# A change to a kernel

A Trainium2 kernel in raw Bass. Each change is traced through the code before it is run; then its result is given, and at the end why.

## The inputs

From the reference program:

~~~python
D_MODEL = 2048
BATCH = 1
SEQ = 512
DEPTH = 1
DEC_BATCH = 8
DEC_SEQ = 8
PAST_LEN = 4096
PAGE_SIZE = 128
N_META = 16
MIX_WIDTH = D_MODEL
GDN_HEAD_DIM = 128
GDN_HEADS = (MIX_WIDTH // 2) // GDN_HEAD_DIM
GDN_KEY_W = GDN_HEADS * GDN_HEAD_DIM
GDN_VAL_W = GDN_HEADS * GDN_HEAD_DIM
HG_HEAD_DIM = 128
HG_EXPAND = 128
HG_HEADS = (MIX_WIDTH - GDN_VAL_W) // HG_HEAD_DIM
HG_KEY_W = HG_HEADS * HG_EXPAND
HG_VAL_W = HG_HEADS * HG_HEAD_DIM
CONV_W = 4
CHUNK = 64
D_FF = 4 * D_MODEL
EPS = 1e-6
SPLIT_SIZES = (GDN_KEY_W, GDN_KEY_W, GDN_VAL_W, GDN_VAL_W, GDN_HEADS, GDN_HEADS,
               HG_KEY_W, HG_KEY_W, HG_VAL_W, HG_VAL_W)
N_IN = 2 * GDN_KEY_W + 2 * GDN_VAL_W + 2 * GDN_HEADS + 2 * HG_KEY_W + 2 * HG_VAL_W
kernel_name = "hymba_gdn_hgrn2_decoder_step"
_drawn_inputs = setup_inputs
def setup_inputs(seed: int = 0) -> dict:
    key = jax.random.key(seed)
    ks = jax.random.split(key, 20)
    f32 = jnp.float32
    nrm = lambda k, shape, s: jax.random.normal(k, shape, f32) * s
    dt = jnp.exp(jax.random.uniform(ks[9], (DEPTH, GDN_HEADS), f32)
                 * (math.log(0.1) - math.log(0.001)) + math.log(0.001))
    return {
        "x_prompt": nrm(ks[0], (BATCH, SEQ, D_MODEL), 1.0),
        "x_sample": nrm(ks[1], (DEC_BATCH, DEC_SEQ, D_MODEL), 1.0),
        "state_gdn_conv": nrm(ks[2], (DEPTH, DEC_BATCH, CONV_W - 1, 3 * GDN_KEY_W), 1.0),
        "state_gdn": nrm(ks[3], (DEPTH, DEC_BATCH, GDN_HEADS, GDN_HEAD_DIM, GDN_HEAD_DIM), 0.1),
        "state_hgrn": nrm(ks[4], (DEPTH, DEC_BATCH, HG_HEADS, HG_EXPAND, HG_HEAD_DIM), 0.5),
        "meta_tokens": nrm(ks[5], (N_META, D_MODEL), 1.0),
        "norm1_w": 1.0 + nrm(ks[6], (DEPTH, D_MODEL), 0.02),
        "w_in": nrm(ks[7], (DEPTH, D_MODEL, N_IN), D_MODEL ** -0.5),
        "conv_w": nrm(ks[8], (DEPTH, CONV_W, 3 * GDN_KEY_W), 0.5),
        "a_log": jnp.log(jax.random.uniform(ks[10], (DEPTH, GDN_HEADS), f32, 1.0, 16.0)),
        "dt_bias": dt + jnp.log(-jnp.expm1(-dt)),
        "gdn_norm_w": 1.0 + nrm(ks[11], (DEPTH, GDN_HEAD_DIM), 0.02),
        "hgrn_lb": nrm(ks[12], (DEPTH, HG_KEY_W), 0.1),
        "hgrn_norm_w": 1.0 + nrm(ks[13], (DEPTH, HG_HEAD_DIM), 0.02),
        "w_out": nrm(ks[14], (DEPTH, MIX_WIDTH, D_MODEL), MIX_WIDTH ** -0.5),
        "norm2_w": 1.0 + nrm(ks[15], (DEPTH, D_MODEL), 0.02),
        "w_up": nrm(ks[16], (DEPTH, D_MODEL, D_FF), D_MODEL ** -0.5),
        "w_down": nrm(ks[17], (DEPTH, D_FF, D_MODEL), D_FF ** -0.5),
        "final_norm_w": 1.0 + nrm(ks[18], (D_MODEL,), 0.02),
    }
def setup_inputs(seed=0):
    import zlib
    import numpy as np
    out = dict(_drawn_inputs(seed))
    spreads = {}
    factors = {'gdn_norm_w': 6.81, 'hgrn_norm_w': 6.804, 'norm2_w': 3.26, 'final_norm_w': 2.834}
    for name, (base, spread) in spreads.items():
        noise = np.random.default_rng([zlib.crc32(name.encode()), seed]).standard_normal(out[name].shape)
        drawn = base * np.exp(spread * noise) if base else spread * noise
        out[name] = __import__('jax').numpy.asarray(drawn.astype(out[name].dtype))
    for name, factor in factors.items():
        out[name] = (out[name] * factor).astype(out[name].dtype)
    return out
~~~

## The kernel

This version passes the check below. Parts that the changes do not touch are left out, as marked.

~~~python
from contextlib import ExitStack
import concourse.bass as bass
from concourse import mybir
F32 = mybir.dt.float32
F32R = mybir.dt.float32r
U8 = mybir.dt.uint8
ALU = mybir.AluOpType
ACT = mybir.ActivationFunctionType
AX = mybir.AxisListType
P = 128
D = 2048
KT = D // P
SB, ST = 8, 8
NS, NM, NP_ = SB * ST, 16, 512
T0 = NS + NM
N = T0 + NP_
HALF = N // 2
NW = 5
HEADS = 8
# ... lines 20 to 23 left out
TAPS = 4
PRE = TAPS - 1
USEQ = PRE + ST
UP0 = SB * USEQ
UW = UP0 + PRE + NM + NP_
CW = UW - PRE
UK = 8
# ... lines 31 to 33 left out
LEVELS = [1, 2, 4, 8, 16, 32, 64]
TN = N - NM
TH = TN // 2
KP = KT // 2
FORMS = 7
UP_PAIRS = DFF // P // 2
CHUNKS = UP_PAIRS // KP
PAIRS = UP_PAIRS + CHUNKS * KP
# ... lines 42 to 47 left out
MIX_GROUPS = [(0, 4), (4, 7), (8, 12), (12, 15)]
# ... lines 49 to 53 left out
EARLY = 8
# ... lines 55 to 84 left out
def w0(c):
# ... lines 86 to 92 stand in the diff
        eng.wait_ge(steps.sem, h * steps.n + i)
# ... lines 94 to 96 left out
        self.sem, self.names, self.n = sem, list(names), len(names)
        self.next = 0
        assert len(set(self.names)) == self.n
    def done(self, ins, name):
        assert self.names[self.next % self.n] == name, (self.names[self.next % self.n], name)
        self.next += 1
        ins.then_inc(self.sem, 1)
    def wait(self, eng, name, h):
        eng.wait_ge(self.sem, h * self.n + (self.names.index(name) + 1))
def spread(stages, first, last):
    n = len(stages)
# ... lines 108 to 116 stand in the diff
START_PE = ["conv_rows", "vec_rows"] + [f"turn{k}" for k in range(KT)] + ["rstd", "cols"]
# ... lines 118 to 139 stand in the diff
def hymba_kernel(nc, io):
    ctx = ExitStack()
    with ctx:
        def sb(name, shape, dt=F32, stack=ctx):
            return stack.enter_context(nc.sbuf_tensor(name, shape, dt))
        def sem(name):
# ... lines 146 to 151 stand in the diff
            y = sb("y", [P, NW, D], stack=s)
# ... lines 153 to 159 left out
        ident = sb("ident", [P, P])
        ones = sb("ones", [P, P])
# ... lines 162 to 178 left out
        with ExitStack() as s:
            tmp = sb("tmp", [P, 12200], stack=s)
# ... lines 181 to 188 stand in the diff
            b_rows = sb("b_rows", [16, N], stack=s)
            b_col = sb("b_col", [P, NW, 16], stack=s)
            e_col = sb("e_col", [P, NW, 16], stack=s)
            lb = sb("lb", [P, HEADS], stack=s)
# ... lines 193 to 206 stand in the diff
        def at(*shape):
# ... lines 208 to 216 left out
        qkv = at(3, N)
        rs = at(2, N)
        aT, qkd, xl, tm, tT = (at(NW, P) for _ in range(5))
        pc = at(NW, 64)
        vbt = at(4, P)
        kdt = at(NW, P)
        r0T, r, vn = at(P), at(P), at(P)
        sc = at(2, P)
        decay = tm
# ... lines 226 to 235 stand in the diff
        hvx = at(SB + 1, P)
        heb, hkd, h_arg, hkk, hqe = (at(N) for _ in range(5))
        hqq = at(HALF)
        hvt, hkdt, ha, hsc = (at(NW, P) for _ in range(4))
# ... lines 240 to 262 left out
                stage = sb("stage", [P, FORMS + 1, TH], stack=s2)
# ... lines 264 to 282 left out
        mx = ctx.enter_context(nc.psum_tensor("mx", [P, 4, 512], F32))
# ... lines 284 to 298 left out
            return first_sum if p == 0 and n < 3 else w_sum[:, 0 if n == 1 else 1]
# ... lines 300 to 305 stand in the diff
        s_unit = sem("unit_done")
# ... lines 307 to 312 left out
        s_hist = sem("history_loaded")
        s_hist_out = sem("history_stored")
# ... lines 315 to 357 left out
        gpe, gact, gdve, gpool = (Steps(sem("gdn_pe"), GDN_PE), Steps(sem("gdn_act"), GDN_ACT),
                                  Steps(sem("gdn_dve"), GDN_DVE), Steps(sem("gdn_pool"), GDN_POOL))
        hpe, hact, hdve = (Steps(sem("hg_pe"), HG_PE), Steps(sem("hg_act"), HG_ACT), Steps(sem("hg_dve"), HG_DVE))
# ... lines 361 to 364 left out
        cpe, cact, cdve = (Steps(sem("start_pe"), START_PE), Steps(sem("start_act"), START_ACT),
                           Steps(sem("start_dve"), START_DVE))
# ... lines 367 to 374 left out
        def _(sp):
# ... lines 376 to 505 left out
            for c in range(NW):
                rows = NS if c == 0 else P
# ... lines 508 to 514 left out
        def _(pool):
            step = [0]
            def built(ins):
                step[0] += 1
                ins.then_inc(s_mask, 1)
                pool.wait_ge(s_mask, step[0])
            def keep(ap, pattern, base, mult, op=ALU.is_ge, fill=0.0):
                built(pool.affine_select(out=ap, in_=ap, compare_op=op, fill=fill, base=base, pattern=pattern,
                                         channel_multiplier=mult))
            cw = io["conv_w"][0].rearrange("w (t p) -> (w t) p", p=P)
            pool.dma_start(conv_rows[:, :], cw).then_inc(s_small, 16)
            pool.dma_start(vec_rows[0:KT, :], io["norm1_w"][0].rearrange("(k p) -> k p", p=P)).then_inc(s_small, 16)
            pool.dma_start(vec_rows[KT:2 * KT, :], io["norm2_w"][0].rearrange("(k p) -> k p", p=P)).then_inc(s_small, 16)
            pool.dma_start(vec_rows[2 * KT:2 * KT + HEADS, :],
                           io["hgrn_lb"][0].rearrange("(k p) -> k p", p=P)).then_inc(s_small, 16)
            pool.dma_start(vec_rows[2 * KT + HEADS:2 * KT + HEADS + 1, :], io["gdn_norm_w"]).then_inc(s_small, 16)
            pool.dma_start(vec_rows[2 * KT + HEADS + 1:2 * KT + HEADS + 2, :], io["hgrn_norm_w"]).then_inc(s_small, 16)
            pool.dma_start(vec_rows[2 * KT + HEADS + 2:VEC_ROWS, :],
                           io["final_norm_w"].rearrange("(k p) -> k p", p=P)).then_inc(s_small, 16)
            built(pool.memset(ident[:, :], 0.0))
            keep(ident[:, :], [[-1, P]], 0, 1, ALU.not_equal, 1.0)
            built(pool.memset(ones[:, :], 1.0))
# ... lines 537 to 555 stand in the diff
            built(pool.memset(run[:, T0:N].rearrange("p (c t) -> p c t", c=4)[:, :, 0:1], 0.0))
# ... lines 557 to 569 left out
            for i, b in enumerate(LEVELS):
                right = masks[:, i, :].rearrange("p (n t b) -> p n t b", t=2, b=b)[:, :, 1, :]
# ... lines 572 to 593 left out
            def mixed(h, base):
                return (mix_dram[:, base + h, :] if isinstance(h, int)
# ... lines 596 to 602 stand in the diff
                else:
                    pool.wait_ge(s_spill[1], 32)
                settle(pool, pool_spare[:, 0:2], gset, "in", h)
                pool.dma_start(state[:, :, :], state_of("state_gdn", h)).then_inc(s_gst, 16)
# ... lines 607 to 610 left out
                pool.dma_start(hstate[:, :, :], state_of("state_hgrn", h)).then_inc(s_hst, 16)
# ... lines 612 to 619 stand in the diff
                        if not first:
                            gpe.wait(pool, "p64", h - 1)
# ... lines 622 to 628 left out
                pool.dma_start(state_of("gdn_sample", h), state[:, :, :]).then_inc(s_gst_out, 16)
# ... lines 630 to 637 left out
            def hg_side(h):
# ... lines 639 to 644 left out
                hdve.wait(pool, f"sc_{NW - 1}", h)
                settle(pool, pool_spare[:, 2:4], hset, "sc", h)
                pool.dma_start(state1_of("hgrn_prompt", h), hsc[:, NW - 1, :]).then_inc(s_hsc_out, 16)
                hdve.wait(pool, "y", h)
# ... lines 649 to 651 left out
                hdve.wait(pool, "sb", h)
                settle(pool, pool_spare[:, 2:4], hset, "sb", h)
# ... lines 654 to 659 stand in the diff
                gdn_in(h, False)
# ... lines 661 to 702 left out
        def win(ap, c, n=P):
            return ap[:, w0(c):w0(c) + n]
        def halves(ap):
            return ap[:, 0:N].rearrange("p (a n) -> p a n", a=2)
        def prompt(ap):
            return ap[:, T0:N].rearrange("p (c t) -> p c t", c=4)
        def level(ap, b):
            lo = 0 if b < 8 else NS if b == 8 else T0
            return ap[:, lo:N].rearrange("p (n t b) -> p n t b", t=2, b=b)
# ... lines 712 to 714 left out
        def ctok(c):
            return 0 if c == 0 else (T0 + P * (c - 1)) // 2
        def bank(i, a, n, rows=P):
            return mx[0:rows, i, a:a + n]
        def wins(i, n=NW, w=P):
            return mxf[:, 512 * i:512 * i + n * w].rearrange("p (c t) -> p c t", c=n)
        def sums(i):
            return mx[:, i:i + 2, 0:HALF]
        def pick(ap, h):
            return ap[:, h:h + 1] if isinstance(h, int) else ap[:, bass.ds(h, 1)]
        @block.tensor
        def _(pe):
# ... lines 727 to 786 left out
            def small_cols():
                cdve.wait(pe, "b", 0)
                cact.wait(pe, "e_exp", 0)
# ... lines 790 to 800 left out
# ... lines 801 to 812 stand in the diff
                    if not first:
                        hact.wait(pe, "oln", h - 1)
# ... lines 815 to 831 stand in the diff
                    gpe.done(ins, "scores")
# ... lines 833 to 835 left out
                elif stage == "turn_k":
# ... lines 837 to 846 stand in the diff
                    gpe.done(pe.transpose(bank(1, P, P), r0T, ident[:, :]), "turn_r0")
# ... lines 848 to 851 left out
                elif stage[0] == "p" and stage != "p64":
# ... lines 853 to 860 left out
                    for c in t_levels(b):
                        left = tm[:, c, :].rearrange("p (n t b) -> p n t b", t=2, b=b)[:, :, 0, :]
# ... lines 863 to 891 left out
                elif stage == "vn0":
                    W(gact, "t32")
                    W(gdve, "tt64")
# ... lines 895 to 905 stand in the diff
                    gpe.done(ins, "st0")
# ... lines 907 to 914 left out
                elif stage[:2] == "st":
                    c = int(stage[3:])
# ... lines 917 to 923 stand in the diff
# ... lines 924 to 926 left out
            def hg(stage, h, next_first):
# ... lines 928 to 933 left out
                elif stage == "turn_v":
                    gact.wait(pe, "oln", h)
# ... lines 936 to 953 left out
# ... lines 954 to 963 stand in the diff
                    W(hact, "eb")
# ... lines 965 to 982 left out
            def conv_in(h, first):
# ... lines 984 to 992 stand in the diff
# ... lines 993 to 1020 left out
            def out_tile(q):
                m, vs = (q, [q]) if q < 2 * EARLY else (q - EARLY, [2 * (q - EARLY), 2 * (q - EARLY) + 1])
                k0 = UK if EARLY <= q < 2 * EARLY else 0
# ... lines 1024 to 1125 left out
        def _(act):
# ... lines 1127 to 1143 left out
            def dump(n):
                q, c = n // NW, n % NW
                rows = T0 if c == 0 else P
# ... lines 1147 to 1166 left out
            def small():
# ... lines 1168 to 1174 left out
                cdve.wait(act, "clamp", 0)
                cact.done(A(bag1, bag1, ACT.Ln, bias=1.0), "b_ln")
                cact.wait(act, "b_ln", 0)
# ... lines 1178 to 1180 left out
                cact.wait(act, "s_exp", 0)
# ... lines 1182 to 1184 left out
            def gdn(stage, h, first):
# ... lines 1186 to 1195 stand in the diff
                    done(A(gate, conv, ACT.Exp, scale=-1.0), "exp")
                    W(gdve, "clamp")
# ... lines 1198 to 1223 stand in the diff
                elif stage == "turn_r0":
                    W(gpe, "turn_r0")
                    done(A(r, bank(1, P, P), ACT.Copy), "r0")
                elif stage == "t1":
# ... lines 1228 to 1236 left out
                elif stage[0] == "t" and stage[1:].isdigit():
                    W(gpe, stage)
                    c0 = 0 if int(stage[1:]) <= 8 else 1
                    done(A(tT[:, c0:, :], wins(2, NW - c0), ACT.Copy), stage)
# ... lines 1241 to 1268 stand in the diff
                done = hact.done
# ... lines 1270 to 1300 left out
                elif stage == "o":
                    W(hpe, "o0")
# ... lines 1303 to 1308 stand in the diff
                    W(hpe, "out")
# ... lines 1310 to 1312 left out
            def split_hi(n):
                k = K_ORDER[n]
                if k in (7, 15):
                    src = go if k == 7 else ho
                    (gdve if k == 7 else hdve).wait(act, "y", HEADS - 1)
                    A(h_hi[:, k, 0:NS], src[:, 0:NS], ACT.Copy)
                    A(h_hi[:, k, NS:TN], src[:, T0:N], ACT.Copy).then_inc(s_k_hi, 1)
                else:
                    g = [i for i, (k0, k1) in enumerate(MIX_GROUPS) if k0 <= k < k1][0]
                    act.wait_ge(s_mixin[g], 32)
                    A(h_hi[:, k, 0:TN], h_lo[:, k, 0:TN].bitcast(F32), ACT.Copy).then_inc(s_k_hi, 1)
            def head(h, first):
                for j in range(16):
                    hi_at(h, 16, 3 + j)
                    if j < 8:
                        for st, pos in HG_STAGES.items():
                            if pos // UK == j and not first:
# ... lines 1330 to 1335 stand in the diff
                                if st == "out" and h == HEADS - 1:
# ... lines 1337 to 1350 left out
            def square(m):
# ... lines 1352 to 1538 left out
        def _(dve):
            dve.memset(dve_spare[:, :], 0.0)
            TT, TS, STT = dve.tensor_tensor, dve.tensor_scalar, dve.scalar_tensor_tensor
# ... lines 1542 to 1613 left out
                cdve.done(dve.tensor_copy(e_col[:, :, :], bank(1, 0, 16 * NW).rearrange("p (c n) -> p c n", c=NW)), "cols")
# ... lines 1615 to 1625 left out
            def convolve(j, h):
                o = conv[:, j, :]
                for t in range(TAPS):
# ... lines 1629 to 1633 left out
                    if t == 0:
                        dve.wait_ge(s_evac, h * 8 + (2 + j))
                        gdve.wait(dve, "conv_in", h)
# ... lines 1637 to 1644 left out
            def gdn(stage, h, first):
                W = lambda steps, name: steps.wait(dve, name, h)
                done = gdve.done
# ... lines 1648 to 1655 stand in the diff
                    done(TS(gze, gze, BIG, None, ALU.min), "zclamp")
# ... lines 1657 to 1660 left out
                    done(TT(qkv[:, :, NS:N], conv[:, :, UP0:CW], gate[:, :, UP0:CW], ALU.mult), "qkv")
# ... lines 1662 to 1686 stand in the diff
                    done(TT(aT, wins(0), decay, ALU.mult), "at")
# ... lines 1688 to 1692 left out
                elif stage == "turn_k":
                    W(gpe, "turn_k")
                    e = e_col[:, :, h + HEADS:h + HEADS + 1] if isinstance(h, int) else e_col[:, :, bass.ds(h + HEADS, 1)]
# ... lines 1696 to 1702 stand in the diff
                    W(gpe, stage)
                    c0 = 0 if b <= 8 else 1
                    left = tm[:, c0:, :].rearrange("p c (n t b) -> p (c n) t b", t=2, b=b)[:, :, 0, :]
# ... lines 1706 to 1711 left out
                elif stage == "vn0":
                    W(gact, "vn0")
                    W(gpe, "scores")
# ... lines 1715 to 1723 stand in the diff
                    if not first:
                        dve.wait_ge(s_gsc_out, h * 16)
                    done(dve.tensor_copy(sc[:, 0, :], bank(2, 0, P)), "sc_0")
# ... lines 1727 to 1737 left out
                elif stage == "out":
# ... lines 1739 to 1742 left out
                    done(TT(go, go, gz[:, :], ALU.mult), "y")
# ... lines 1744 to 1753 stand in the diff
                o = level(h_arg, b)
                hact.wait(dve, f"e{b}", h)
# ... lines 1756 to 1762 stand in the diff
                b = LEVELS[i]
                W = lambda steps, name: steps.wait(dve, name, h)
# ... lines 1765 to 1770 stand in the diff
                    dve.copy_predicated(ha[NS:T0, 0, NS + 8:T0], pmask[NS:T0, i, m0:m0 + 8],
                                        mx[NS:T0, i % 2, m0:m0 + 8])
                right = ha[:, c0:, :].rearrange("p c (n t b) -> p (c n) t b", t=2, b=b)[:, :, 1, :]
# ... lines 1774 to 1776 left out
            def hg(stage, h, nxt):
# ... lines 1778 to 1814 left out
                    done(dve.tensor_copy(hkdt, wins(2)), "kdt")
# ... lines 1816 to 1818 left out
                    done(dve.tensor_copy(hsc[:, 0, :], bank(0, 0, P)), "sc_0")
# ... lines 1820 to 1847 left out
                elif stage == "out":
# ... lines 1849 to 1852 left out
# ... lines 1853 to 1871 stand in the diff
                h = h_hi[:, k, 0:TN].bitcast(F32)
                if k in (7, 15):
                    src = go if k == 7 else ho
                    TT(h_lo[:, k, 0:NS], src[:, 0:NS], h[:, 0:NS], ALU.subtract)
                    TT(h_lo[:, k, NS:TN], src[:, T0:N], h[:, NS:TN], ALU.subtract).then_inc(s_k_lo, 1)
                else:
                    TT(h_lo[:, k, 0:TN], h_lo[:, k, 0:TN].bitcast(F32), h, ALU.subtract).then_inc(s_k_lo, 1)
# ... lines 1879 to 2178 left out
    arrays, io = {}, {}
# ... lines 2180 to 2182 left out
        io[name] = nc.dram_tensor(f"in_{name}", a.shape, mybir.dt.from_np(a.dtype), kind="ExternalInput").ap()
    for name, shape in _OUTS:
        io[name] = nc.dram_tensor(f"out_{name}", shape, F32, kind="ExternalOutput").ap()
# ... lines 2186 to 2188 left out
~~~

## The check

Each version is built for the chip and then run in the instruction-level simulator with its race detector on. The run must end, and the outputs must be finite and agree with the reference within bounds. A version can fail by a data race, a semaphore race, a deadlock, NaN or inf, wrong values, a read of memory that it has not written, or a refusal by the build. The simulator fills memory that was never written with NaN and refuses most reads of bytes that still belong to an earlier tile.

## Change 1, to the kernel above

~~~diff
--- before.py
+++ after.py
@@ -86,7 +86,7 @@
     return 0 if c == 0 else T0 + P * (c - 1)
 def wn(c):
     return T0 if c == 0 else P
-MASK_STEPS = 5 + 1 + 2 + 2 + 4 + 5 + 4 + 1 + len(LEVELS) * (3 + NW) + NW
+MASK_STEPS = 5 + 2 + 4 + 5 + 4 + 1 + len(LEVELS) * (3 + NW) + NW
 def settle(eng, spare, steps, name, h):
     i = steps.names.index(name)
     if i or not isinstance(h, int) or h:
@@ -108,9 +108,10 @@
     return {s: first + (i * (last - first)) // max(n - 1, 1) for i, s in enumerate(stages)}
 INV = [b for b in LEVELS if b > 1]
 T_STEPS = [f"{s}{b}" for b in INV[:-1] for s in ("p", "tp", "t")]
-GDN_STAGES = {"gates": 0, "norms": 14, "rows": 15, "scores": 20, "turn_v": 21, "turn_k": 22, "ws0": 23, "turn_r0": 24,
+GDN_STAGES = {"gates": 0, "conv_out": 4, "norms": 14, "rows": 15, "scores": 18, "turn_v": 19, "turn_k": 20, "ws0": 21,
+              "turn_r0": 22,
               **spread(["t1"] + T_STEPS + ["p64", "tp64", "vn0", "st0"]
-                       + [f"{s}_{c}" for c in range(1, NW) for s in ("ws", "vn", "st")], 25, 57),
+                       + [f"{s}_{c}" for c in range(1, NW) for s in ("ws", "vn", "st")], 23, 57),
               "out": 61}
 HG_STAGES = {"gates": 0, "conv_in": 5, "gates_b": 8, "turn_v": 10, "turn_k": 18, "stw": 20, "diag": 22,
              **spread([f"l{b}" for b in LEVELS] + ["o", "out", "st0"], 24, 58)}
@@ -118,22 +119,21 @@
 START_ACT = ["ln", "exp", "a", "lb", "b_exp", "b_ln", "b_sig", "s_exp", "s_ln", "e_exp"]
 START_DVE = ["params", "ssq0"] + [f"x{k}" for k in range(KT)] + ["ssum", "diag", "rstd", "lb0", "lb1", "lb2", "lb3",
              "one_lb", "dt", "clamp", "abs", "soft", "g", "b", "e_arg", "cols"]
-GDN_PE = (["conv_in", "conv_out", "norms", "rows", "scores", "turn_v", "turn_k", "ws0", "turn_r0", "t1"] + T_STEPS
+GDN_PE = (["conv_in", "conv_out", "norms", "scores", "turn_v", "turn_k", "ws0", "turn_r0", "t1"] + T_STEPS
           + ["p64", "tp64", "vn0", "o0", "st0"] + [f"{s}_{c}" for c in range(1, NW) for s in ("ws", "vn", "st", "o")]
           + ["out"])
-GDN_ACT = (["conv_out", "exp", "ln", "sig", "zexp", "zln", "zsig", "square", "rln", "rexp", "brow", "eb", "decay",
-            "vt", "r0", "t1"] + [f"{s}{b}" for b in INV[:-1] for s in ("p", "t")] + ["p64", "vn0", "o0"]
+GDN_ACT = (["exp", "ln", "sig", "conv_out", "zexp", "zln", "zsig", "decay", "square", "eb", "rln", "rexp", "vt", "r0", "t1"] + [f"{s}{b}" for b in INV[:-1] for s in ("p", "t")] + ["p64", "vn0"]
            + [f"{s}_{c}" for c in range(1, NW) for s in ("vn", "o")] + ["osq", "oln", "oexp"])
-GDN_DVE = (["conv_in", "conv_0", "conv_1", "conv_2", "last", "sel", "clamp", "zclamp", "qkv", "zs", "qn", "kn", "kb",
-            "vb", "diff", "keb", "qe", "dm", "at", "qkd", "tt0", "tt1", "kd", "r0"] + [f"t{b}" for b in INV[:-1]]
-           + ["tt64", "vx", "sb_scale", "sb", "sc_0"] + [f"{s}_{c}" for c in range(1, NW) for s in ("r", "sc")]
+GDN_DVE = (["conv_in", "conv_0", "conv_1", "conv_2", "last", "diff", "clamp", "zclamp", "qkv", "zs", "dm", "vb", "kn",
+            "kb", "qn", "keb", "qe", "at", "qkd", "tt0", "tt1", "kd", "o0s", "r0"] + [f"t{b}" for b in INV[:-1]]
+           + ["tt64", "vx", "sb_scale", "o0", "sb", "sc_0"] + [f"{s}_{c}" for c in range(1, NW) for s in ("r", "sc")]
            + ["y1", "y"])
 GDN_POOL = [f"x{b}" for b in INV]
 HG_PE = ["turn_v", "turn_k", "stw", "diag"] + [f"l{b}" for b in LEVELS] + ["o0", "o", "out", "st0"]
 HG_ACT = (["exp", "zexp", "ln", "lnlb", "sig", "zln", "zsig", "eb", "kdexp", "vt"] + [f"e{b}" for b in LEVELS]
           + ["o0", "o", "osq", "oln", "oexp"])
 LEVEL_DVE = [s for i, b in enumerate(LEVELS[1:]) for s in ([f"a{LEVELS[i]}", f"q{b}", f"kk{b}"] + ([f"arg{2 * b}"] if b < 64 else []))]
-HG_DVE = (["clamp", "zclamp", "g", "b", "k0", "k", "kdarg", "kd", "arg1", "vx", "kdt", "q1", "kk1", "arg2", "sc_0"]
+HG_DVE = (["clamp", "zclamp", "g", "b", "k0", "k", "kdarg", "kd", "arg1", "vx", "kdt", "q1", "arg2", "sc_0"]
           + [f"sc_{c}" for c in range(1, NW)] + ["diag", "qe", "zs"] + LEVEL_DVE + ["a64"]
           + ["y1", "y", "sb_scale", "sb"])
 HG_POOL = ["zero"]
@@ -146,6 +146,7 @@
             return ctx.enter_context(nc.semaphore(name))
         xT_dram = nc.dram_tensor("xT_scratch", [D, N], F32, kind="Internal").ap().rearrange("(k p) n -> p k n", p=P)
         mix_dram = nc.dram_tensor("mix_scratch", [D, N], F32, kind="Internal").ap().rearrange("(k p) n -> p k n", p=P)
+        rows_dram = nc.dram_tensor("rows_scratch", [2, HEADS, N], F32, kind="Internal").ap()
         u_dram = nc.dram_tensor("u_forms", [UP_PAIRS, FORMS + 1, P, TH], F32, kind="Internal").ap()
         x1_dram = nc.dram_tensor("x1_scratch", [KP, P, 4, TH], F32, kind="Internal").ap()
         with ExitStack() as s:
@@ -181,8 +182,8 @@
             u = sb("u", [P, 3, UW], stack=s)
             gz = sb("gz", [P, N], stack=s)
             hq, hf, hv, hz, ho = (sb(n, [P, N], stack=s) for n in ("hq", "hf", "hv", "hz", "ho"))
-            last = sb("last", [P, 3, (SB + 1) * PRE], stack=s)
-            hist_out = sb("hist_out", [(SB + 1) * PRE, 3, P], stack=s)
+            last = sb("last", [P, (SB + 1) * PRE, 3], stack=s)
+            hist_out = sb("hist_out", [3 * (SB + 1) * PRE, P], stack=s)
             state = sb("state", [P, SB, P], stack=s)
             hstate = sb("hstate", [P, SB, P], stack=s)
             beta_rows = sb("beta_rows", [16, N], stack=s)
@@ -193,14 +194,13 @@
             one_lb = sb("one_lb", [P, HEADS], stack=s)
             lb_tmp = sb("lb_tmp", [P, 2, HEADS], stack=s)
             conv_w = sb("conv_w_t", [P, TAPS, 3, HEADS], stack=s)
-            hist_in = sb("hist_in", [P, 3, P], stack=s)
+            hist_in = sb("hist_in", [3 * SB * PRE, P], stack=s)
             masks = sb("masks", [P, len(LEVELS), P], stack=s)
             pmask = sb("pmask", [P, len(LEVELS), NW * 64], U8, stack=s)
             imask = sb("imask", [P, NW, P], U8, stack=s)
             causal = sb("causal", [P, NW, P], stack=s)
             seq_rows = sb("seq_rows", [P, SB + 1], stack=s)
             run = sb("run", [P, N], stack=s)
-            one_hot = sb("one_hot", [16, 16], stack=s)
             dt_bias = sb("dt_bias_c", [16, 1], stack=s)
             a_exp = sb("a_exp", [16, 1], stack=s)
         top = [0]
@@ -226,10 +226,11 @@
         gze = xl.rearrange("p a b -> p (a b)")[:, 0:N]
         conv_f = conv.rearrange("p a b -> p (a b)")
         gate_f = gate.rearrange("p a b -> p (a b)")
-        b_row, eb, qe = (conv_f[:, i * N:i * N + N] for i in range(3))
+        eb, qe = (conv_f[:, i * N:i * N + N] for i in range(1, 3))
+        qe_keb = tmp[:, 2 * N:2 * N + 2 * 3 * CW].rearrange("p (a n) -> p a n", a=2)
         kb, vb, keb = (gate_f[:, i * N:i * N + N] for i in range(3))
         vx = gate_f[:, 0:(SB + 1) * P].rearrange("p (a b) -> p a b", a=SB + 1)
-        sel = [tT.rearrange("p a b -> p (a b)")[0:16, 0:N], kdt.rearrange("p a b -> p (a b)")[0:16, 0:N]]
+        beta_row, b_row = (t.rearrange("p a b -> p (a b)")[:, 0:N] for t in (kdt, tT))
         go = qkv[:, 0, :]
         top[0] = 3 * CW
         hl, hb, hk = (at(N) for _ in range(3))
@@ -300,6 +301,8 @@
         s_x = [sem(f"x_loaded{i}") for i in range(4)]
         s_small = sem("small_loaded")
         s_rates = sem("rates_loaded")
+        s_rows_out = sem("gate_rows_stored")
+        s_rows = sem("head_rows_loaded")
         s_w = [sem(f"weights_loaded{i}") for i in range(RAW)]
         s_hi = sem("weights_hi")
         s_lo = sem("weights_lo")
@@ -537,19 +540,16 @@
             built(pool.memset(eps[:, :], EPS))
             built(pool.memset(pool_spare[:, :], 0.0))
             assert step[0] == 5
-            hist = io["state_gdn_conv"][0].rearrange("b j n -> (b j) n").rearrange("r (t n) -> r t n", t=3)
-            hist_s = io["conv_sample"][0].rearrange("b j n -> (b j) n").rearrange("r (t n) -> r t n", t=3)
-            hist_p = io["conv_prompt"][0].rearrange("b j n -> (b j) n").rearrange("r (t n) -> r t n", t=3)
+            hist = io["state_gdn_conv"][0].rearrange("b j (t n) -> (b j t) n", t=3)
+            hist_s = io["conv_sample"][0].rearrange("b j (t n) -> (b j t) n", t=3)
+            hist_p = io["conv_prompt"][0].rearrange("b j (t n) -> (b j t) n", t=3)
             def cols(ap, h):
-                return ap[:, :, h * P:h * P + P] if isinstance(h, int) else ap[:, :, bass.ds(h * P, P)]
-            built(pool.memset(hist_in[:, :, :], 0.0))
-            pool.dma_start(hist_in[0:SB * PRE, :, :], cols(hist, 0)).then_inc(s_hist, 16)
+                return ap[:, h * P:h * P + P]
+            pool.dma_start(hist_in[:, :], cols(hist, 0)).then_inc(s_hist, 16)
             built(pool.memset(dt_bias[:, :], 0.0))
             built(pool.memset(a_exp[:, :], 0.0))
             pool.dma_start(dt_bias[HEADS:16, :], io["dt_bias"].rearrange("a n -> n a")).then_inc(s_rates, 16)
             pool.dma_start(a_exp[HEADS:16, :], io["a_log"].rearrange("a n -> n a")).then_inc(s_rates, 16)
-            built(pool.memset(one_hot[:, :], 0.0))
-            keep(one_hot[:, :], [[-1, 16]], 0, 1, ALU.not_equal, 1.0)
             built(pool.memset(run[:, :], 1.0))
             built(pool.memset(seq(run)[:, :, 0:1], 0.0))
             built(pool.memset(run[:, NS:NS + 1], 0.0))
@@ -596,7 +596,7 @@
                         else mix_dram[:, bass.ds(h + base, 1), :].rearrange("p k n -> p (k n)"))
             def hist_load(h):
                 gpe.wait(pool, "conv_in", h)
-                pool.dma_start(hist_in[0:SB * PRE, :, :], cols(hist, h + 1)).then_inc(s_hist, 16)
+                pool.dma_start(hist_in[:, :], cols(hist, h + 1)).then_inc(s_hist, 16)
             def gdn_in(h, first):
                 if not first:
                     pool.wait_ge(s_gst_out, h * 16)
@@ -612,8 +612,8 @@
             def gdn_side(h, first):
                 gact.wait(pool, "conv_out", h)
                 settle(pool, pool_spare[:, 0:2], gset, "hist_out", h)
-                pool.dma_start(cols(hist_s, h), hist_out[0:SB * PRE, :, :]).then_inc(s_hist_out, 16)
-                pool.dma_start(cols(hist_p, h), hist_out[SB * PRE:, :, :]).then_inc(s_hist_out, 16)
+                pool.dma_start(cols(hist_s, h), hist_out[0:3 * SB * PRE, :]).then_inc(s_hist_out, 16)
+                pool.dma_start(cols(hist_p, h), hist_out[3 * SB * PRE:, :]).then_inc(s_hist_out, 16)
                 gdve.wait(pool, "at", h)
                 for b in INV:
                     if b == 2:
@@ -654,6 +654,10 @@
                 pool.dma_start(state_of("hgrn_sample", h), hstate[:, :, :]).then_inc(s_hst_out, 16)
             gdn_in(0, True)
             hist_load(0)
+            cact.wait(pool, "b_sig", 0)
+            cdve.wait(pool, "b", 0)
+            pool.dma_start(rows_dram[0], beta_rows[0:HEADS, :]).then_inc(s_rows_out, 16)
+            pool.dma_start(rows_dram[1], b_rows[HEADS:16, :]).then_inc(s_rows_out, 16)
             gdn_side(0, True)
             for h in range(1, HEADS):
                 hg_in(h - 1)
@@ -801,12 +805,13 @@
             def gdn(stage, h, first):
                 W = lambda steps, name: steps.wait(pe, name, h)
                 if stage == "gates":
+                    pass
+                elif stage == "conv_out":
                     W(gdve, "last")
                     if not first:
                         hdve.wait(pe, "sb", h - 1)
-                    for j in range(3):
-                        ins = pe.transpose(bank(0, j * P, P, (SB + 1) * PRE), last[:, j, :], ident[:, :])
-                    gpe.done(ins, "conv_out")
+                    gpe.done(pe.transpose(bank(0, 0, P, 3 * (SB + 1) * PRE), last[:, :, :].rearrange("p q j -> p (q j)"),
+                                          ident[:, :]), "conv_out")
                 elif stage == "norms":
                     W(gact, "square")
                     W(gact, "conv_out")
@@ -815,17 +820,10 @@
                     token_sums(0, rs[:, 0, :])
                     gpe.done(token_sums(2, rs[:, 1, :]), "norms")
                 elif stage == "rows":
-                    W(gdve, "sel")
-                    W(gact, "rln")
-                    for i in range(2):
-                        for half in range(2):
-                            ins = mm(mx[:, 2 * i + half, 0:HALF], ones[0:16, :],
-                                     sel[i][:, half * HALF:half * HALF + HALF], start=True, stop=True)
-                    gpe.done(ins, "rows")
+                    pass
                 elif stage == "scores":
-                    W(gdve, "vb")
-                    W(gact, "brow")
-                    for i, right in ((0, kb), (2, qkv[:, 0, :])):
+                    for i, right, made in ((0, kb, "kb"), (2, qkv[:, 0, :], "qn")):
+                        W(gdve, made)
                         for c in range(NW):
                             ins = mm(mxf[:, 512 * i + c * P:512 * i + c * P + P], win(qkv[:, 1, :], c), win(right, c),
                                      start=True, stop=True)
@@ -837,10 +835,12 @@
                     W(gdve, "qkd")
                     gpe.done(turns(2, lambda c: win(qkv[:, 1, :], c), range(NW)), "turn_k")
                 elif stage == "ws0":
-                    W(gdve, "keb")
+                    W(gdve, "qe")
                     pe.wait_ge(s_gst, h * 16 + 16)
+                    both = bank(1, 0, 2 * NS).rearrange("p (a n) -> p a n", a=2)
                     for b in range(SB):
-                        ins = mm(bank(1, ST * b, ST), state[:, b, :], keb[:, ST * b:ST * b + ST], start=True, stop=True)
+                        ins = mm(both[:, :, ST * b:ST * b + ST], state[:, b, :], qe_keb[:, :, ST * b:ST * b + ST],
+                                 start=True, stop=True)
                     gpe.done(ins, "ws0")
                 elif stage == "turn_r0":
                     W(gdve, "r0")
@@ -895,11 +895,7 @@
                     gpe.done(mm(bank(1, 384, P), tT[:, 0, :], r, start=True, stop=True), "vn0")
                 elif stage == "st0":
                     W(gact, "vn0")
-                    for b in range(SB):
-                        mm(bank(3, ST * b, ST), state[:, b, :], qe[:, ST * b:ST * b + ST], start=b == 0,
-                           stop=False, skip_group_check=True)
-                    ins = mm(bank(3, 0, T0), vn, qkd[:, 0, 0:T0], start=False, stop=True, skip_group_check=True)
-                    gpe.done(ins, "o0")
+                    gpe.done(mm(bank(3, 0, T0), vn, qkd[:, 0, 0:T0], start=True, stop=True), "o0")
                     W(gdve, "vx")
                     for i, n_ in ((0, 4), (1, 4), (2, 1)):
                         ins = mm(bank(i, 0, n_ * P), kdt[:, 0, :], vx[:, 4 * i:4 * i + n_, :], start=True, stop=True)
@@ -917,7 +913,7 @@
                     W(gact, f"vn_{c}")
                     gpe.done(mm(bank(2, P * (c - 1), P), kdt[:, c, :], vn, start=True, stop=True), stage)
                     if c == 1:
-                        W(gact, "o0")
+                        W(gdve, "o0")
                     mm(bank(3, P * (c - 1), P), sc[:, (c - 1) % 2, :], win(qe, c), start=True, stop=False)
                     gpe.done(mm(bank(3, P * (c - 1), P), vn, qkd[:, c, :], start=False, stop=True), f"o_{c}")
                 else:
@@ -954,10 +950,12 @@
                 elif stage[0] == "l":
                     b = int(stage[1:])
                     i = LEVELS.index(b)
-                    W(hdve, f"kk{b}")
+                    W(hdve, f"kk{b}" if i else "q1")
                     W(hdve, "sc_4" if i < 2 else f"a{LEVELS[i - 2]}")
+                    n_ = 64 if b == 64 else P
                     for c in t_levels(b):
-                        ins = mm(bank(i % 2, 64 * c, 64), win(hkk, c), hqq[:, ctok(c):ctok(c) + 64], start=True, stop=True)
+                        left = win(hkk if i else hk, c, n_)
+                        ins = mm(bank(i % 2, 64 * c, 64, n_), left, hqq[:, ctok(c):ctok(c) + 64], start=True, stop=True)
                     hpe.done(ins, stage)
                 elif stage == "o":
                     W(hdve, "a64")
@@ -984,9 +982,8 @@
                 pe.wait_ge(s_hist, h * 16 + 16)
                 if not first:
                     gdve.wait(pe, "sc_4", h - 1)
-                for j in range(3):
-                    ins = pe.transpose(bank(2, P * j, P), hist_in[:, j, :], ident[:, :])
-                gpe.done(ins, "conv_in")
+                n_ = 3 * SB * PRE
+                gpe.done(pe.transpose(bank(2, 0, n_), hist_in[:, :], ident[0:n_, 0:n_]), "conv_in")
             def mixer_at(stages, run_stage, j):
                 def after(k):
                     for st, pos in stages.items():
@@ -1186,10 +1183,6 @@
                 W = lambda steps, name: steps.wait(act, name, h)
                 done = gact.done
                 if stage == "gates":
-                    W(gpe, "conv_out")
-                    if not first:
-                        act.wait_ge(s_hist_out, h * 32)
-                    done(A(hist_out[:, :, :], wins(0, 3)[0:(SB + 1) * PRE], ACT.Copy), "conv_out")
                     W(gdve, "conv_2")
                     if not first:
                         hdve.wait(act, "y", h - 1)
@@ -1198,26 +1191,27 @@
                     done(A(gate, gate, ACT.Ln, bias=1.0), "ln")
                     W(gact, "ln")
                     done(A(gate, gate, ACT.Exp, scale=-1.0), "sig")
+                    W(gpe, "conv_out")
+                    if not first:
+                        act.wait_ge(s_hist_out, h * 32)
+                    done(A(hist_out[:, :], bank(0, 0, P, 3 * (SB + 1) * PRE), ACT.Copy), "conv_out")
                     act.wait_ge(s_evac, h * 8 + 5)
                     done(A(gze, gz[:, :], ACT.Exp, scale=-1.0), "zexp")
                     W(gdve, "zclamp")
                     done(A(gze, gze, ACT.Ln, bias=1.0), "zln")
                     W(gact, "zln")
                     done(A(gze, gze, ACT.Exp, scale=-1.0), "zsig")
+                    W(gdve, "diff")
+                    done(A(decay, decay, ACT.Exp), "decay")
                     W(gdve, "qkv")
                     done(A(rs, qkv[:, 0:2, :], ACT.Square), "square")
+                    act.wait_ge(s_rows, h * 32 + 32)
+                    done(A(eb, b_row, ACT.Exp), "eb")
                 elif stage == "norms":
                     W(gpe, "norms")
                     done(A(rs.rearrange("p a (b n) -> p (a b) n", b=2), mx[:, :, 0:HALF], ACT.Ln, bias=eps[:, :]), "rln")
                     W(gact, "rln")
                     done(A(rs, rs, ACT.Exp, scale=-0.5), "rexp")
-                elif stage == "rows":
-                    W(gpe, "rows")
-                    done(A(halves(b_row), sums(2), ACT.Copy), "brow")
-                    W(gact, "brow")
-                    done(A(eb, b_row, ACT.Exp), "eb")
-                    W(gdve, "diff")
-                    done(A(decay, decay, ACT.Exp), "decay")
                 elif stage == "turn_v":
                     W(gpe, "turn_v")
                     done(A(vbt, wins(0, 4), ACT.Copy), "vt")
@@ -1241,28 +1235,29 @@
                 elif stage == "vn0":
                     W(gpe, "vn0")
                     done(A(vn, bank(1, 384, P), ACT.Copy), "vn0")
-                elif stage == "st0":
-                    W(gpe, "o0")
-                    done(A(go[:, 0:T0], bank(3, 0, T0), ACT.Copy), "o0")
                 elif stage[:2] == "vn":
                     c = int(stage[3:])
                     W(gpe, stage)
                     done(A(vn, bank(1, P * (c - 1), P), ACT.Copy), stage)
-                elif stage[:2] == "st":
+                elif stage[:3] == "st_":
                     c = int(stage[3:])
                     W(gpe, f"o_{c}")
                     done(A(win(go, c), bank(3, P * (c - 1), P), ACT.Copy), f"o_{c}")
                     if c == NW - 1:
                         W(gact, f"o_{c}")
+                        W(gdve, "o0")
                         done(A(rs[:, 0, :], go, ACT.Square), "osq")
                 elif stage == "out":
                     W(gpe, "out")
                     done(A(halves(rs[:, 1, :]), sums(0), ACT.Ln, bias=eps[:, :], scale=1.0 / P), "oln")
                     W(gact, "oln")
                     done(A(rs[:, 1, :], rs[:, 1, :], ACT.Exp, scale=-0.5), "oexp")
+            def rows_load(h):
+                for i, row in enumerate((beta_row, b_row)):
+                    act.dma_start(row, rows_dram[i, h:h + 1, :].to_broadcast([P, N])).then_inc(s_rows, 16)
             def decays(b, h):
                 hdve.wait(act, f"arg{b}", h)
-                v = h_arg[:, (0 if b < 8 else NS if b == 8 else T0):N]
+                v = level(h_arg, b)[:, :, 1, :] if b == 1 else h_arg[:, (0 if b < 8 else NS if b == 8 else T0):N]
                 hact.done(A(v, v, ACT.Exp), f"e{b}")
             def hg(stage, h):
                 W = lambda steps, name: steps.wait(act, name, h)
@@ -1303,6 +1298,8 @@
                     done(A(ho[:, 0:T0], bank(2, 0, T0), ACT.Copy), "o0")
                     W(hpe, "o")
                     done(A(prompt(ho[:, :]), wins(3, 4), ACT.Copy), "o")
+                    if h < HEADS - 1:
+                        rows_load(h + 1)
                     W(hact, "o")
                     done(A(h_arg, ho[:, :], ACT.Square), "osq")
                 elif stage == "out":
@@ -1330,6 +1327,9 @@
                                 hg(st, h - 1)
                         if first and j == 1:
                             small()
+                        if first and j == 6:
+                            act.wait_ge(s_rows_out, 32)
+                            rows_load(0)
                     else:
                         for st, pos in GDN_STAGES.items():
                             if pos // UK == j - 8:
@@ -1648,8 +1648,11 @@
                 if stage == "gates":
                     if not first:
                         dve.wait_ge(s_hsc_out, h * 16)
-                    TS(sel[0], beta_rows[:, :], pick(one_hot, h), None, ALU.mult)
-                    done(TS(sel[1], b_rows[:, :], pick(one_hot, h + HEADS), None, ALU.mult), "sel")
+                    dve.wait_ge(s_rows, h * 32 + 32)
+                    for c in range(NW):
+                        ins = TS(decay[:, c, :], win(b_row, c), pick(b_col[:, c, :], h + HEADS), 0.0,
+                                 ALU.subtract, ALU.min)
+                    done(ins, "diff")
                     W(gact, "exp")
                     done(TS(gate, gate, BIG, None, ALU.min), "clamp")
                     W(gact, "zexp")
@@ -1662,25 +1665,21 @@
                     W(gact, "zsig")
                     done(TT(gz[:, :], gz[:, :], gze, ALU.mult), "zs")
                 elif stage == "norms":
+                    W(gact, "decay")
+                    done(TT(decay, decay, causal[:, :, :], ALU.mult), "dm")
+                    W(gdve, "qkv")
+                    done(TT(vb, qkv[:, 2, :], beta_row, ALU.mult), "vb")
                     W(gact, "rexp")
+                    done(TT(qkv[:, 1, :], qkv[:, 1, :], rs[:, 1, :], ALU.mult), "kn")
+                    W(gdve, "kn")
+                    done(TT(kb, qkv[:, 1, :], beta_row, ALU.mult), "kb")
                     done(STT(qkv[:, 0, :], qkv[:, 0, :], float(P) ** -0.5, rs[:, 0, :], ALU.mult, ALU.mult), "qn")
-                    done(TT(qkv[:, 1, :], qkv[:, 1, :], rs[:, 1, :], ALU.mult), "kn")
                 elif stage == "rows":
-                    W(gpe, "rows")
-                    W(gdve, "kn")
-                    done(TT(halves(kb), halves(qkv[:, 1, :]), sums(0), ALU.mult), "kb")
-                    done(TT(halves(vb), halves(qkv[:, 2, :]), sums(0), ALU.mult), "vb")
-                    W(gact, "brow")
-                    for c in range(NW):
-                        ins = TS(decay[:, c, :], win(b_row, c), pick(b_col[:, c, :], h + HEADS), 0.0,
-                                 ALU.subtract, ALU.min)
-                    done(ins, "diff")
                     W(gact, "eb")
                     W(gdve, "kb")
                     done(TT(keb, kb, eb, ALU.mult), "keb")
+                    W(gdve, "qn")
                     done(TT(qe, qkv[:, 0, :], eb, ALU.mult), "qe")
-                    W(gact, "decay")
-                    done(TT(decay, decay, causal[:, :, :], ALU.mult), "dm")
                 elif stage == "scores":
                     W(gpe, "scores")
                     W(gdve, "dm")
@@ -1696,7 +1695,8 @@
                     done(TT(kdt, wins(2), e.to_broadcast([P, NW, P]), ALU.mult), "kd")
                 elif stage == "ws0":
                     W(gpe, "ws0")
-                    TT(r0T[:, 0:NS], vb[:, 0:NS], bank(1, 0, NS), ALU.subtract)
+                    done(dve.tensor_copy(go[:, 0:NS], bank(1, 0, NS)), "o0s")
+                    TT(r0T[:, 0:NS], vb[:, 0:NS], bank(1, NS, NS), ALU.subtract)
                     done(dve.tensor_copy(r0T[:, NS:P], vb[:, NS:P]), "r0")
                 elif stage[:2] == "tp" and stage != "tp64":
                     b = int(stage[2:])
@@ -1715,9 +1715,12 @@
                     done(TT(vx, vn.unsqueeze(1).to_broadcast([P, SB + 1, P]),
                             seq_rows[:, :].unsqueeze(2).to_broadcast([P, SB + 1, P]), ALU.mult), "vx")
                 elif stage == "st0":
-                    W(gpe, "o0")
+                    W(gpe, "ws0")
                     last_ = seq(eb)[:, :, ST - 1:ST].to_broadcast([P, SB, P])
                     done(TT(state[:, :, :], state[:, :, :], last_, ALU.mult), "sb_scale")
+                    W(gpe, "o0")
+                    dve.tensor_copy(go[:, NS:T0], bank(3, NS, NM))
+                    done(TT(go[:, 0:NS], go[:, 0:NS], bank(3, 0, NS), ALU.add), "o0")
                     W(gpe, "st0")
                     W(gdve, "sb_scale")
                     done(TT(state[:, :, :], state[:, :, :], wins(0, SB), ALU.add), "sb")
@@ -1744,10 +1747,11 @@
             def level_arg(i, h):
                 b = LEVELS[i]
                 if i:
-                    hdve.wait(dve, f"kk{LEVELS[i - 1]}", h)
+                    hdve.wait(dve, "q1" if i == 1 else f"kk{LEVELS[i - 1]}", h)
                 v, o = level(hb, b), level(h_arg, b)
                 ref = v[:, :, 0, b - 1:b].to_broadcast([P, v.shape[1], b])
-                TT(o[:, :, 0, :], ref, v[:, :, 0, :], ALU.subtract)
+                if i:
+                    TT(o[:, :, 0, :], ref, v[:, :, 0, :], ALU.subtract)
                 hdve.done(TT(o[:, :, 1, :], v[:, :, 1, :], ref, ALU.subtract), f"arg{b}")
             def level_ops(i, h):
                 b = LEVELS[i]
@@ -1756,7 +1760,8 @@
                 if i:
                     hpe.wait(dve, f"l{LEVELS[i - 1]}", h)
                 hdve.done(TT(compact(hqq, b), level(hq, b)[:, :, 1, :], o[:, :, 1, :], ALU.mult), f"q{b}")
-                hdve.done(TT(level(hkk, b)[:, :, 0, :], level(hk, b)[:, :, 0, :], o[:, :, 0, :], ALU.mult), f"kk{b}")
+                if i:
+                    hdve.done(TT(level(hkk, b)[:, :, 0, :], level(hk, b)[:, :, 0, :], o[:, :, 0, :], ALU.mult), f"kk{b}")
                 if i + 1 < len(LEVELS):
                     level_arg(i + 1, h)
             def take_level(i, h):
@@ -1765,6 +1770,9 @@
                 W(hpe, f"l{b}")
                 W(hdve, f"a{LEVELS[i - 1]}" if i else "diag")
                 settle(dve, dve_spare, dset, f"l{b}", h)
+                if b == 64:
+                    hdve.done(dve.tensor_copy(ha[0:64, 1:, 64:P], wins(i % 2, NW, 64)[0:64, 1:, :]), "a64")
+                    return
                 c0 = 0 if b < 8 else 1
                 if b == 8:
                     m0 = NS // 2
@@ -1853,19 +1861,16 @@
                     done(TT(ho[:, :], ho[:, :], hz[:, :], ALU.mult), "y")
             def history(h):
                 gpe.wait(dve, "conv_in", h)
-                for j in range(3):
-                    ins = dve.tensor_copy(u[:, j, 0:UP0].rearrange("p (b t) -> p b t", b=SB)[:, :, 0:PRE],
-                                          bank(2, j * P, SB * PRE).rearrange("p (b t) -> p b t", b=SB))
-                gdve.done(ins, "conv_in")
+                gdve.done(dve.tensor_copy(u[:, :, 0:UP0].rearrange("p j (b t) -> p j b t", b=SB)[:, :, :, 0:PRE],
+                                          bank(2, 0, 3 * SB * PRE).rearrange("p (b q j) -> p j b q", b=SB, j=3)), "conv_in")
             def save_last(h):
                 dve.wait_ge(s_evac, h * 8 + 4)
                 if h == 0:
                     dve.wait_ge(s_spill[1], 32)
                 n_ = SB * PRE
-                for j in range(3):
-                    dve.tensor_copy(last[:, j, 0:n_].rearrange("p (b t) -> p b t", b=SB),
-                                    u[:, j, 0:UP0].rearrange("p (b t) -> p b t", b=SB)[:, :, ST:USEQ])
-                gdve.done(dve.tensor_copy(last[:, :, n_:n_ + PRE], u[:, :, UW - PRE:UW]), "last")
+                dve.tensor_copy(last[:, 0:n_, :].rearrange("p (b q) j -> p j b q", b=SB),
+                                u[:, :, 0:UP0].rearrange("p j (b t) -> p j b t", b=SB)[:, :, :, ST:USEQ])
+                gdve.done(dve.tensor_copy(last[:, n_:n_ + PRE, :].rearrange("p q j -> p j q"), u[:, :, UW - PRE:UW]), "last")
             def split_lo(n):
                 k = K_ORDER[n]
                 dve.wait_ge(s_k_hi, KT + n + 1)
~~~

### Trace

1. Hunks in order.
- `MASK_STEPS` drops 1 + 2 (`s_mask`).
- `GDN_STAGES`: new `conv_out` at 4; scores..turn_r0 move 2 earlier.
- Step lists reordered; `rows`, `brow`, `sel`, `kk1` go; `o0` moves ACT to DVE; `o0s` new.
- `rows_dram` [2, 8, 592]; `last`, `hist_out`, `hist_in` reshaped; `one_hot` gone.
- `beta_row` aliases `kdt`, `b_row` aliases `tT`; `qe_keb` a view of `tmp`.
- New `s_rows_out`, `s_rows`.
- Pool: history DMAs 2-D; stores to `rows_dram`.
- PE: one transpose each for conv_out (bank 0) and conv_in (bank 2); `ws0` writes two blocks in bank 1; `o0` one matmul; hgrn level 1 reads `hk`, level 64 is 64 wide.
- ACT: conv_out, decay, eb moved; `rows_load` in hg "o" and at j == 6.
- DVE: diff moved to gates; dm, vb, kn, kb, qn in norms; `o0s`, `o0`; level edits; merged history copies.

2. Counts. Three `built` calls go (`hist_in` memset, two for `one_hot`); the constant loses 1 + 2 = 3, a match. Printed `done` order: ACT exp, ln, sig, conv_out, zexp, zln, zsig, decay, square, eb, rln, rexp; DVE diff, clamp, zclamp, qkv, zs, dm, vb, kn, kb, qn, keb, qe, then o0s, r0, then sb_scale, o0, sb, sc_0. Both follow the new lists. The ACT branch becomes `"st_"`, so "st0" falls through with no `done`.

3. Shapes. `hist_in` has 3·8·3 = 72 rows, `hist_out` 81; both under 128. `hist` rows are (b j t) with 1024 columns, sliced `h*128`. The transpose gives bank 2 [128, 72], read as (b q j), tap then tensor, the same order. `last` flattened (q j) gives 81 rows: 0:72 samples, 72:81 prompt. `hist_in` is now fully written by its DMA, so the memset is not needed.

4. `qe_keb`. N = 592, UW = 88 + 3 + 16 + 512 = 619, CW = 616, 3·CW = 1848. Block 0 starts at 1184 = `qe` if `conv` is at 0; block 1 at 3032 = 1848 + 1184 = `keb` if `gate` follows. The allocation lines are left out; `top[0] = 3 * CW` for the hgrn overlay fits that. In `ws0`, columns 0:64 take state·qe and 64:128 state·keb; DVE reads `bank(1, 0, NS)` into `go` and `bank(1, NS, NS)` for `r0T`. Each matmul has `start=True` on its own columns, with no accumulation. `W(gdve, "qe")` is count-based and keb precedes qe, so both inputs are covered.

5. `go[:, 0:NS]` overwrites q at `o0s`. Readers of `qkv[:, 0]`: PE scores (before `ws0` in PE's count, and `o0s` does `W(gpe, "ws0")`), DVE qn (in place, awaited by qe), DVE qe (PE `ws0` waited on it), ACT square (rexp awaited by DVE norms). All are ordered. At `o0` the add reads `go` after a long chain through r0. `osq` gains `W(gdve, "o0")`, and PE st_1 waits `W(gdve, "o0")` before reusing bank 3. `sb_scale` now waits `ws0`, the last PE reader of `state`.

6. `s_rows` values. Head 0: `act.wait_ge(s_rows_out, 32)` then two DMAs, total 32; waits are h·32 + 32 = 32. Head 1: 64. Head 7: 256, from `rows_load(7)` in hg "o" of h = 6. Every wait is on a full pair. Can pair h+1 start before the wait of head h? hg(h) runs in head h+1, after ACT's own eb wait and after DVE diff, which ACT awaited for decay. It cannot. `rows_dram` is stored after "b_sig" and "b"; `small()` runs at j == 1, before j == 6, so no cycle forms there.

7. `rows_load(h+1)` overwrites `kdt` and `tT`. Last readers in GDN head h: PE st_4 and vn_4. ACT waited `W(gpe, "o_4")` in head h before issuing the DMA, which covers them. Within a head: `kd` writes `kdt` after turn_k, itself after scores, which waits `kb` (vb precedes). `tT` is first rewritten by tt0/tt1, downstream of `keb`, which waits eb, and of `at`. Is `tT` or `kdt` overlaid by hgrn buffers? GDN `at` offsets, if they start at 2·1848 = 3696: qkv to 5472, rs 6656, aT 7296, qkd 7936, xl 8576, tm 9216, tT 9856, pc 10176, vbt 10688, kdt 11328, r0T/r/vn 11712, sc 11968, under 12200. Hgrn from 1848: hl, hb, hk to 3624; hvx 4776; heb 5368, hkd 5960, h_arg 6552, hkk 7144, hqe 7736; hqq 8032; hvt 8672, hkdt 9312, ha 9952, hsc 10592. So `ha` (9312:9952) overlaps `tT` (9216:9856), and `hkdt` touches 9216:9312; `kdt` (10688 up) is clear. Some allocation lines are left out, so the offsets are approximate.

8. That overlap explains the placement: the load follows `W(hpe, "o")`. `ha` is read by the PE "o" stage (`W(hdve, "a64")`), so it is finished. `hkdt` is read by stw and possibly by st0, the last item of `HG_PE`, after "o". `hvx` and `hkdt` together resemble GDN's st0, which reads only window 0 (`kdt[:, 0, :]`); window 0 of `hkdt` is 8672:8800, outside `b_row` (9216:9808). The overlapped part 9216:9312 is window 4, which stw would use. The hg st0 lines are left out. `hsc` begins at 9952, beyond 9808, so the Pool store of `hsc[:, 4]` is clear.

9. `decay` aliases `tm` (8576:9216), now written at gates by diff; it overlaps `hvt` tail and `hkdt` windows 0-3. The removed `sel[0]` write came after `dve.wait_ge(s_hsc_out, h * 16)` only. Does hg st0 of head h−1 finish reading `hkdt[:, 0]` first? DVE runs its hg st0 part ("sb_scale", "sb") earlier in program order, and "sb" consumes the PE st0 result in PSUM, so DVE has waited on it. With `s_rows` implying `hpe "o"`, `hvt` is also released. Earlier `tm` readers of head h−1 precede the awaited chain.

10. Banks. ACT reads bank 0 at conv_out after `W(gpe, "conv_out")`; PE norms keeps `W(gact, "conv_out")`. Scores lost `W(gact, "brow")` but waits `kb`, after kn, after rexp, after rln, so the banks 0-3 are read out. In `ws0` DVE reads bank 1 before r0, and turn_r0 waits `r0`. At `o0` DVE reads bank 3 while PE st0 writes banks 0-2, all different. Deadlock: ACT does sig before waiting conv_out; PE conv_out needs only `last` and hg "sb".

11. Hgrn levels. For b = 1 the left argument is ref − v = 0, so exp = 1 and `hk` equals `hkk` on left tokens; other rows are masked by the predicate. `hkk` right positions: level 2 writes left slots (0,1 mod 4), reading the rest through `win(hkk, c)`. Token 3 mod 4 was never written under `hkk` before either, and token 2 mod 4 now joins it; these bytes hold GDN's `rs`/`aT` data from head h, finite and masked out. Level 64 reads only 64 written columns and copies [0:64]. `arg2` waits `q1`, the last reader of `h_arg`. `l2`'s `kk2` write follows `l1`.

12. Weighing. Step lists, counts and shapes agree. The riskiest new access is the `rows_load` DMA into `tT`, which overlaps `ha`; `W(hpe, "o")` just before it closes it, with `W(gpe, "o_4")` for the GDN readers. The broadcast-source DMA is allowed, since the Trainium skill's "DMA: Bandwidth & Descriptors" permits a repeating source. No fault follows from the printed lines; the forecast is a pass.

Verdict before the run: it passes the check (chance of passing: 62 in 100).

### Result

The version passed the check. It also gave the right result on a Trainium2 chip.

## Why change 1 passed

A near version failed with a data race:

~~~text
PsumBankConflict: PSUM bank conflict (core 0): Activation READ(mx) and the earlier DVE READ(mx) both use PSUM bank 5, partitions 0-31, and nothing orders them: the earlier instruction is DVE instruction #138 and engine Activation is only synchronized with DVE instructions through #134.
Prior Instruction I-28774 : DVE TensorTensor wait:S[gdn_pe]>=7 out=[dt.float32@tmp_set+11328:[[12200, 128], [1, 64]]] in=[dt.float32@tmp_set+2440:[[12200, 128], [1, 64]], dt.float32@mx_set+576:[[2048, 128], [1, 64]]] op=AluOpType.subtract 
[cut]
~~~

From that version to this one (the hunks that bear on the fault; 2 others are left out):

~~~diff
--- before.py
+++ after.py
@@ -1218,7 +1216,4 @@
                     W(gpe, "turn_v")
                     done(A(vbt, wins(0, 4), ACT.Copy), "vt")
-                elif stage == "ws0":
-                    W(gpe, "ws0")
-                    done(A(go[:, 0:NS], bank(1, 0, NS), ACT.Copy), "o0s")
                 elif stage == "turn_r0":
                     W(gpe, "turn_r0")
@@ -1241,12 +1236,9 @@
                     W(gpe, "vn0")
                     done(A(vn, bank(1, 384, P), ACT.Copy), "vn0")
-                elif stage == "st0":
-                    W(gpe, "o0")
-                    done(A(go[:, NS:T0], bank(3, NS, NM), ACT.Copy), "o0")
                 elif stage[:2] == "vn":
                     c = int(stage[3:])
                     W(gpe, stage)
                     done(A(vn, bank(1, P * (c - 1), P), ACT.Copy), stage)
-                elif stage[:2] == "st":
+                elif stage[:3] == "st_":
                     c = int(stage[3:])
                     W(gpe, f"o_{c}")
@@ -1704,4 +1696,5 @@
                 elif stage == "ws0":
                     W(gpe, "ws0")
+                    done(dve.tensor_copy(go[:, 0:NS], bank(1, 0, NS)), "o0s")
                     TT(r0T[:, 0:NS], vb[:, 0:NS], bank(1, NS, NS), ALU.subtract)
                     done(dve.tensor_copy(r0T[:, NS:P], vb[:, NS:P]), "r0")
@@ -1727,5 +1720,5 @@
                     done(TT(state[:, :, :], state[:, :, :], last_, ALU.mult), "sb_scale")
                     W(gpe, "o0")
-                    W(gact, "o0s")
+                    dve.tensor_copy(go[:, NS:T0], bank(3, NS, NM))
                     done(TT(go[:, 0:NS], go[:, 0:NS], bank(3, 0, NS), ALU.add), "o0")
                     W(gpe, "st0")
~~~

The exposed place is the `ws0` stage. TensorE now leaves two blocks in bank 1 of `mx`: columns 0:64 for `go` and 64:128 for `r0T`. The deciding rule is in the Trainium skill, "PSUM — Partial Sum Buffer": two engines on one bank and quadrant at the same time collide, even when both only read and the columns are disjoint. The message applies the same rule.

The near version gave the first block to ScalarE, `A(go[:, 0:NS], bank(1, 0, NS), ACT.Copy)`, and the second to VectorE, each behind `W(gpe, "ws0")` alone. The message's prior instruction is the subtract `TT(r0T[:, 0:NS], vb[:, 0:NS], bank(1, NS, NS), ...)`. Its `mx_set+576` is 512 + 64, and `gdn_pe>=7` is `ws0`, seventh in `GDN_PE`. The ScalarE side is cut from the message; it is likely that copy.

This version reads both blocks on VectorE, through `dve.tensor_copy(go[:, 0:NS], bank(1, 0, NS))`. ScalarE's next printed read of bank 1 waits `W(gpe, "turn_r0")`, and that transpose waits `W(gdve, "r0")`. The same chain protected the subtract in the original kernel, where no ScalarE read stood beside it.

Bank 3 had the same split after `W(gpe, "o0")` in the near version. No run shows that conflict (not run). Here `dve.tensor_copy(go[:, NS:T0], bank(3, NS, NM))` keeps both reads on VectorE.

The trace in hindsight. Steps 4 and 10 decided it: VectorE reads both blocks of bank 1, and `turn_r0` waits `r0`. The trace never stated the two-reader rule and ranked `rows_load` as the riskiest access.

Step 9 is false in one detail: "`hkdt` windows 0-3". `tm` spans 8576:9216 and window 4 starts at 8672 + 512 = 9184, so 32 elements of window 4 overlap too.

The message supports the offsets assumed in steps 4 and 7: `vb` at 2440 = 1848 + 592, and `r0T` at 11328.

Steps 8 and 9 rested on the left-out hgrn `st0` and `stw` lines, and step 11 on unprinted masks. The clean race check and the correct chip result close those doubts for these runs.

To carry over. When one matmul stage leaves two results in the same PSUM bank, list the engine that reads each block. Two engines waiting only on the producer can collide even on disjoint columns of one bank and quadrant, so there both reads must be on one engine or be ordered by a wait.
